# A change to a kernel

A Trainium2 kernel in raw Bass. Each change is traced through the code before it is run; then its result is given, and at the end why.

## The inputs

From the reference program:

~~~python
D_MODEL = 1024
BATCH = 1
SEQ = 256
DEPTH = 1
CHUNK = 64
Q_BLOCK = 128
HEAD_DIM = 64
D_MIX = D_MODEL
SB_HEADS = 8
SB_WIDTH = SB_HEADS * HEAD_DIM
RW_WIDTH = D_MIX - SB_WIDTH
RW_HEADS = RW_WIDTH // HEAD_DIM
DECAY_LORA = 64
AAA_LORA = 64
GATE_LORA = 128
RW_PROJ = 3 * RW_WIDTH + DECAY_LORA + AAA_LORA + GATE_LORA
PROJ_WIDTH = 3 * SB_WIDTH + RW_PROJ
D_FF = 2816
FFN_HALF = 0.5
RMS_EPS = 1e-6
LNX_EPS = 64e-5
GRID_W = 64
CTX_LEN = 256
EPS = 1e-6
N_HEADS = 8
HEAD_DIM_2 = D_MODEL // 16
QK_W = N_HEADS * 2 * HEAD_DIM_2
V_W = N_HEADS * 2 * HEAD_DIM_2
ATTN_SCALE = HEAD_DIM_2 ** -0.5
ROT_FREQS = HEAD_DIM_2 // 4
ROPE_BASE = 10000.0
LAMBDA_STD = 0.1
F_GROUPS = 4
F_GROUP_DIM = D_MODEL // 8
F_W = F_GROUPS * F_GROUP_DIM
Q_OFF = 0
K_OFF = Q_OFF + QK_W
V_OFF = K_OFF + QK_W
F_OFF = V_OFF + V_W
GA_OFF = F_OFF + F_W
GF_OFF = GA_OFF + D_MODEL
PROJ_W = GF_OFF + D_MODEL
N_GROUPS = 4
EXPERTS_PER_GROUP = 4
N_EXPERTS = N_GROUPS * EXPERTS_PER_GROUP
def setup_inputs(seed=0):
    out = dict(first_inputs(seed))
    for name, value in second_inputs(seed + 1).items():
        if name != "x":
            out[name + "_2"] = value
    return out
def setup_inputs(seed=0):
    import zlib
    import numpy as np
    out = dict(_drawn_inputs(seed))
    spreads = {}
    factors = {'sb_q_norm': 3.624,
     'sb_k_norm': 3.914,
     'rw_w2': 5.597,
     'rw_a0': 3.681,
     'rw_k_k': 4.615,
     'rw_k_a': 3.308,
     'rw_ln_w': 3.91,
     'rw_ln_b': 8.0,
     'norm_ffn2': 3.319,
     'b_mod_2': 3.524,
     'norm1_g_2': 8.0,
     'norm2_g_2': 6.545,
     'lam_q1_2': 64.0,
     'lam_k1_2': 64.0,
     'lam_q2_2': 5.192,
     'lam_k2_2': 4.702,
     'subln_g_2': 8.0,
     'b_router_group_2': 8.0,
     'b_router_expert_2': 8.0,
     'final_g_2': 8.106}
    for name, (base, spread) in spreads.items():
        noise = np.random.default_rng([zlib.crc32(name.encode()), seed]).standard_normal(out[name].shape)
        drawn = base * np.exp(spread * noise) if base else spread * noise
        out[name] = __import__('jax').numpy.asarray(drawn.astype(out[name].dtype))
    for name, factor in factors.items():
        out[name] = (out[name] * factor).astype(out[name].dtype)
    return out
~~~

## The kernel

This version passes the check below. Parts that the changes do not touch are left out, as marked.

~~~python
from contextlib import ExitStack
import numpy as np
import concourse.bass as bass
from concourse import mybir
P = 128
F32 = mybir.dt.float32
F32R = mybir.dt.float32r
U32 = mybir.dt.uint32
ACT = mybir.ActivationFunctionType
ALU = mybir.AluOpType
AX_X = mybir.AxisListType.X
T = 256
TT = T // P
D = 1024
# ... lines 15 to 17 left out
HD = 64
CH = 64
# ... lines 20 to 39 left out
def constant_table():
    c = np.zeros((P, N_CONST), np.float64)
    def put(name, a):
        at, n = CONSTS[name]
# ... lines 44 to 50 left out
    strict = (i[:, None] < i[None, :]) * 1.0
# ... lines 52 to 69 left out
    kn = 2 * np.pi * (np.outer(tok, tok) % T) / T
# ... lines 71 to 99 left out
    for name, (at, n) in VEC_AT.items():
# ... lines 101 to 110 left out
    for name, (at, n) in ROW_AT.items():
# ... lines 112 to 116 left out
def build(nc, a, out):
    ctx = ExitStack()
    with ctx:
# ... lines 120 to 140 left out
        for what, count, tags in (("ss", 2, ("n1", "n2", "n3", "ctx", "n4", "n5", "n6")),
                                  ("root", 2, ("n1", "n2", "n3", "ctx", "n4", "n5", "n6")),
                                  ("scaled", 2, ("n1", "n2", "n3", "ctx", "n4", "n5")),
                                  ("turned", 4, ("n1", "n2", "n3", "ctx", "n4", "n5")),
                                  ("cols_a", 4, ("ctx", "n4", "n5")),
                                  ("cols_v", 4, ("ctx", "n4", "n5")),
# ... lines 147 to 151 left out
        for group, events in shared.items():
# ... lines 153 to 156 left out
        def S(name):
            group = base.get(name, (name, 0))[0]
            if group not in sems:
                sems[group] = ctx.enter_context(nc.semaphore(group))
            return sems[group]
        def W(name, n):
            before = base.get(name, (name, 0))[1]
            return S(name), n + before if before else n
        def sb(name, shape):
            return ctx.enter_context(nc.sbuf_tensor(name, shape, F32))
# ... lines 167 to 180 left out
        ps = ctx.enter_context(nc.psum_tensor("ps", [P, 8, 512], F32))
        def C(name):
            at, n = CONSTS[name]
            return cst[:, at:at + n]
        def V(name, i=0):
            at, _ = VEC_AT[name]
            return vec[:, at + i:at + i + 1]
        def A(blk, n=1024, off=0):
            return arena[:, blk * 1024 + off:blk * 1024 + off + n]
# ... lines 190 to 193 left out
        ident, ones, head_mean = C("ident"), C("ones"), C("head_mean")
        def slot(n):
            return ring[:, (n % RING) * SLOT:(n % RING + 1) * SLOT]
        def cols(n):
# ... lines 198 to 280 left out
        kk, sq, kf = tiles(13), tiles(14), tiles(15)
        arz = A(16, 4096).rearrange("p (q k c j n) -> p q k c j n", q=2, k=4, c=NCH, j=2)
        b_bar, k_bar, bonus = tiles(20), tiles(21), tiles(22)
        vz = A(0, 2048).rearrange("p (q t n) -> p q t n", q=2, t=TT)
        b_tok = A(13).rearrange("p (t n) -> p t n", t=TT)
        k_tok = A(10).rearrange("p (t n) -> p t n", t=TT)
        ab_t, rb_t, ak_t, rk_t = (A(j).rearrange("p (i n) -> p i n", n=CH) for j in (6, 7, 8, 9))
# ... lines 288 to 295 stand in the diff
            return ap.rearrange("p (b two n) -> p b two n", two=2, n=2 ** level)[:, :, odd, :]
        def blocks_of_8(ap, level, odd):
            return ap.rearrange("p i (b two n) -> p i b two n", two=2, n=2 ** level)[:, :, :, odd, :]
        level_a = [A(j).rearrange("p (i n) -> p i n", n=CH) for j in (20, 21)]
        rhs_z, u_z = (A(j).rearrange("p (q n) -> p q n", q=2) for j in (20, 21))
# ... lines 301 to 330 left out
        past = CONSTS["causal"][0] + P
# ... lines 332 to 348 left out
        EPS_COL, LNX_COL = C("eps")[:, 0:1], C("eps")[:, 1:2]
        def banks(b0):
            return ps[:, b0:b0 + 2, :].rearrange("p b (f n) -> p (b f) n", f=2)
# ... lines 352 to 361 left out
        def _(sp):
# ... lines 363 to 390 left out
            for i in range(24):
                vec_, part = divmod(i, 4)
# ... lines 393 to 411 left out
            def expert_pair(e0, it, first=False):
                def load_expert(m, src):
# ... lines 414 to 421 left out
                    sp.dma_start(exp_slot(m).rearrange("p (k n) -> p k n", k=src.shape[1]), src).then_inc(
# ... lines 423 to 433 left out
            sp.dma_start(gb[:, 0, :], a["rows"][:, 0:D].broadcast_to([P, D])).then_inc(S("final_gain"), 16)
            with sp.Fori(1, E // 2 - 1) as pair:
                expert_pair(pair * 2, pair)
# ... lines 437 to 445 left out
        def _(pool):
# ... lines 447 to 449 left out
            c0 = VEC_AT["c_2"][0]
            for r in range(2):
                pool.tensor_copy(c_pad[:, :, r], vec[:, c0 + 8 * r:c0 + 8 * r + 8]).then_inc(S("c_padded"), 1)
            pool.wait_ge(*W("w_used", N_FFN1 + 3 * FFC))
            pool.memset(r_scan, 1.0).then_inc(S("reset_ones"), 1)
# ... lines 455 to 465 stand in the diff
                        pool.wait_ge(*W("tt_added", 2 * (level - 2) + t + 1))
                    s8 = slice(8 * t, 8 * t + 8)
                    pool.tensor_tensor(level_a[level % 2][:, s8, :], ab_t[:, s8, :],
                                       C("levels")[:, level * CH:(level + 1) * CH].unsqueeze(1).broadcast_to(
                                           [P, 8, CH]), ALU.mult).then_inc(S("level_a"), 1)
            pool.wait_ge(*W("inv_x", 12))
# ... lines 472 to 474 left out
            for j in range(4):
                gates = mod_rows.rearrange("p (v n) -> p v n", n=256)[32 * j:32 * j + 1, 2:6:3, :]
                pool.tensor_tensor(gates, gates, gate_bias[32 * j:32 * j + 1, :, :], ALU.add).then_inc(
# ... lines 478 to 485 left out
        def _(pe):
# ... lines 487 to 490 left out
            def mm(out_, lhsT, rhs, start=True, stop=True, group=False):
                return pe.matmul(out_, lhsT, rhs, start=start, stop=stop, skip_group_check=group)
# ... lines 493 to 503 left out
            def mm3(out_, w, h, start=True, stop=True, group=False):
                for i, j in ((0, 0), (1, 0), (0, 1)):
                    m = pe.matmul(out_, w[i], h[j], start=start and i + j == 0, stop=stop and j == 1,
                                  skip_group_check=group)
                return m
            def ffn(n0, tag):
                def half(n, bank, it, first=False):
# ... lines 511 to 564 left out
            def mod_part(i):
                vec_, part = divmod(i, 4)
                weight(N_WMOD + i)
                if i == 0:
                    pe.wait_ge(*W("c_padded", 2))
                    pe.wait_ge(*W("gram_k_masked", 8))
                if i == 16:
                    pe.wait_ge(*W("mod_kept", 1))
                w = slot(N_WMOD + i).rearrange("p (k n) -> p k n", k=2)
                at_ = 256 * (vec_ % 2)
                for k in range(2):
                    for j in range(4):
                        m = mm(ps[32 * j:32 * j + 32, 6 + vec_ // 2 % 2, at_:at_ + 256], c_pad[:, 2 * part + k, :],
                               w[:, k, 256 * j:256 * j + 256], start=part == 0 and k == 0,
                               stop=part == 3 and k == 1, group=True)
                m.then_inc(S("w_used"), 1)
            def mod_turned():
# ... lines 582 to 587 left out
                for q, vec_ in enumerate(MOD_VECTORS[2:]):
                    by_four = mod_rows[:, 256 * vec_:256 * (vec_ + 1)].rearrange("p (n k) -> p k n", k=4)
# ... lines 590 to 620 left out
            def four(b0, f, sem):
                for k in range(4):
                    m = f(ps[:, b0 + k // 2, (k % 2) * T:(k % 2 + 1) * T], k)
                    if k % 2:
                        m.then_inc(S(sem), 1)
# ... lines 626 to 640 left out
            four(6, lambda o, k: mm(o, head_mean, sq[:, k, :]), "kk_ms")
# ... lines 642 to 645 left out
            four(4, lambda o, k: mm(o, head_mean, bonus[:, k, :]), "bonus_sum")
# ... lines 647 to 656 left out
            four(4, lambda o, k: mm(o, head_mean, sb_sq_q[:, k, :]), "q_ms")
# ... lines 658 to 667 left out
            four(6, lambda o, k: mm(o, head_mean, sb_sq_k[:, k, :]), "k_ms")
# ... lines 669 to 682 left out
            gram(b_bar, 0, 0, "gram_b")
            gram(b_bar, 1, 2, "gram_b")
            pe.wait_ge(*W("q_ready", 1))
            pe.wait_ge(*W("kn", 1))
            pe.wait_ge(*W("k_tok", 2))
            pe.wait_ge(*W("b_tok", 2))
# ... lines 689 to 749 stand in the diff
                            m = mm(ps[half, bank, h * CH:(h + 1) * CH], w[half, i, :], r[half, i, :])
                        else:
                            m = mm(ps[half, bank, h * CH // 2:(h + 1) * CH // 2], w[half, i, :],
                                   blocks_of(r[half, i, :], level, int(what == "tt")))
                m.then_inc(S("inv_" + what), 1)
            for level in range(6):
                for t in range(TT):
# ... lines 757 to 770 stand in the diff
                    if level < 5:
                        pe.wait_ge(*W("t_added", 2 * level + t))
                        inv(level, t, "t")
                    pe.wait_ge(*W("tt_added", 2 * level + t))
                    inv(level, t, "tt")
            for c in range(NCH):
                t, base = c // 2, (c % 2) * CH
                rows_ = slice(base, base + CH)
# ... lines 779 to 781 left out
                for h in range(8):
                    o = ps[rows_, 0, h * CH:(h + 1) * CH]
                    if c:
                        mm(o, arz[:, h % 2, h // 2, c, 0, :], state[:, c % 2, h // 2, :], stop=False)
                    m = mm(o, ak_t[:, 8 * t + h, :], vz[:, c % 2, t, h * HD:(h + 1) * HD], start=c == 0)
                m.then_inc(S("rec_rhs"), 1)
                mod_part(16 + 2 * c)
                pe.wait_ge(*W("rhs_kept", c + 1))
                for h in range(8):
                    m = mm(ps[rows_, 1, h * CH:(h + 1) * CH], inv_tt[:, 8 * t + h, :],
                           rhs_z[:, c % 2, h * HD:(h + 1) * HD])
                m.then_inc(S("rec_u"), 1)
                mod_part(17 + 2 * c)
# ... lines 795 to 797 left out
                if c < NCH - 1:
                    for h in range(8):
                        o = ps[(h % 2) * HD:(h % 2 + 1) * HD, 4, (h // 2) * HD:(h // 2 + 1) * HD]
                        mm(o, b_tok[:, t, h * HD:(h + 1) * HD], u_z[:, c % 2, h * HD:(h + 1) * HD], stop=False)
                        m = mm(o, k_tok[:, t, h * HD:(h + 1) * HD], vz[:, c % 2, t, h * HD:(h + 1) * HD],
# ... lines 803 to 806 left out
                for h in range(8):
                    o = ps[(h % 2) * HD:(h % 2 + 1) * HD, 2 + c % 2, (h // 2) * CH:(h // 2 + 1) * CH]
                    if c:
                        mm(o, state[:, c % 2, h // 2, :], arz[:, h % 2, h // 2, c, 1, :], stop=False)
                    mm(o, u_z[:, c % 2, h * HD:(h + 1) * HD], rb_t[:, 8 * t + h, :], start=c == 0, stop=False)
                    m = mm(o, vz[:, c % 2, t, h * HD:(h + 1) * HD], rk_t[:, 8 * t + h, :], start=False)
                m.then_inc(S("rec_y"), 1)
            pe.wait_ge(*W("y_kept", 4))
            four(0, lambda o, k: mm(o, head_mean, y_rw[:, k, :]), "y_mean")
# ... lines 816 to 872 left out
            def scores(h):
                pe.wait_ge(*W("roped_q", 4))
                pe.wait_ge(*W("roped_k", 4))
                for t in range(TT):
                    if h:
                        pe.wait_ge(*W("att_p", 2 * (2 * (h - 1) + t + 1)))
                    for i in range(2):
                        rows_ = slice(i * HD, (i + 1) * HD)
# ... lines 881 to 1095 left out
        def _(act):
            def f(out_, in_, func, **kw):
                return act.activation(out_, in_, func, **kw)
            def fetch(func):
                f(small[:, 70:71], EPS_COL, func)
            def norm(tag):
                for t in range(TT):
# ... lines 1103 to 1108 left out
                    f(rstd[:, t:t + 1], ssum[:, t:t + 1], ACT.Sqrt, scale=1.0 / D, bias=EPS_COL).then_inc(
                        S(tag + "_root"), 1)
            def norm_cols(tag, gain, shift=None, b0=0, c=1):
                for k in range(4, 8):
                    act.wait_ge(*W(tag + "_turned", k // 2 + 1))
                    f(hall[:, c, k, :], ps[:, b0 + k // 2, (k % 2) * T:(k % 2 + 1) * T], ACT.Identity,
                      scale=gain(k), bias=shift(k) if shift else 0.0).then_inc(S(tag + "_cols_a"), 1)
            def norm_cols_hi(tag, gain):
                for k in range(KT):
                    act.wait_ge(*W(tag + "_turned", k // 2 + 1))
                    f(h_hi[:, k, :], ps[:, 4 + k // 2, (k % 2) * T:(k % 2 + 1) * T], ACT.Copy,
                      scale=gain(k)).then_inc(S(tag + "_hi"), 1)
# ... lines 1121 to 1162 left out
            def high_in(j):
                n = N_WIN + j
                act.wait_ge(*W(f"w_in_slot{n % RING}", 16 * (n // RING + 1)))
                f(win_hi(j), cols(n), ACT.Copy).then_inc(S("win_hi"), 1)
# ... lines 1167 to 1177 left out
            def copy_out(j):
                act.wait_ge(*W("w_used", N_WIN + j + 1))
                bank = ps[:, j % 4, :].rearrange("p (f n) -> p f n", f=2)
# ... lines 1181 to 1192 left out
                f(o, bank, ACT.Copy).then_inc(S("win_copied"), 1)
# ... lines 1194 to 1199 left out
            for k in range(4):
                act.wait_ge(*W("lora_w", k // 2 + 1))
                f(sig_w[:, k, :], ps[:, 4 + k // 2, (k % 2) * T:(k % 2 + 1) * T], ACT.Sigmoid,
                  bias=V("rw_w0", k)).then_inc(S("sig_w"), 1)
            for k in range(4):
                act.wait_ge(*W("lora_a", k // 2 + 1))
                f(av[:, k, :], ps[:, 6 + k // 2, (k % 2) * T:(k % 2 + 1) * T], ACT.Sigmoid,
                  bias=V("rw_a0", k)).then_inc(S("sig_a"), 1)
            copy_out(2)
            act.wait_ge(*W("cum", 1))
            f(w_in_, cum, ACT.Exp, scale=-DECAY).then_inc(S("decays"), 1)
            f(w_inv, cum, ACT.Exp, scale=DECAY).then_inc(S("decays"), 1)
            act.wait_ge(*W("cum", 2))
            f(w_ex, sig_w, ACT.Exp, scale=-DECAY).then_inc(S("decays"), 1)
# ... lines 1214 to 1219 left out
            f(sq, kk, ACT.Square).then_inc(S("kk_sq"), 1)
# ... lines 1221 to 1228 left out
            f(sq, banks(6), ACT.Sqrt, scale=float(HD)).then_inc(S("kk_norm"), 1)
# ... lines 1230 to 1244 left out
            f(sb_sq_q, banks(4), ACT.Sqrt, bias=EPS_COL).then_inc(S("q_root"), 1)
            copy_out(10)
            act.wait_ge(*W("win_copied", 11))
            f(sb_sq_k, kn, ACT.Square).then_inc(S("k_sq"), 1)
# ... lines 1249 to 1253 left out
            f(sb_sq_k, banks(6), ACT.Sqrt, bias=EPS_COL).then_inc(S("k_root"), 1)
            copy_out(12)
            act.wait_ge(*W("arz", 4))
            for t in range(TT):
                act.wait_ge(*W("k_turned", t + 1))
                f(k_tok[:, t, :], ps[:, 6 + t, :], ACT.Copy).then_inc(S("k_tok"), 1)
            bias_at = ROW_AT["b_mod_2"][0]
            gate_rows = a["rows"][:, bias_at:bias_at + 6 * D].rearrange("o (g v n) -> o g v n", g=2, v=3)
# ... lines 1262 to 1305 stand in the diff
                    act.wait_ge(*W("inv_x", i + 1))
                    if level > 1:
                        act.wait_ge(*W("inv_tt", i - 3))
                        act.wait_ge(*W("inv_t", i - 3))
                    f(inv_x[:, 8 * t:8 * t + 8, :], ps[:, t, :].rearrange("p (i n) -> p i n", n=CH),
                      ACT.Copy).then_inc(S("x_kept"), 1)
            keep_mod(1)
            for c in range(NCH):
                rows_ = slice((c % 2) * CH, (c % 2 + 1) * CH)
                act.wait_ge(*W("rec_rhs", c + 1))
                act.wait_ge(*W("u_zero", 1))
                f(rhs_z[rows_, c % 2, :], ps[rows_, 0, :], ACT.Copy).then_inc(S("rhs_kept"), 1)
# ... lines 1318 to 1321 left out
            for j in range(2):
                act.wait_ge(*W("y_centred", j + 1))
                f(sq[:, 2 * j:2 * j + 2, :], y_c[:, 2 * j:2 * j + 2, :], ACT.Square).then_inc(S("y_sq"), 1)
            act.wait_ge(*W("y_var", 2))
            f(y_n, banks(2), ACT.Sqrt, bias=LNX_COL).then_inc(S("y_root"), 1)
# ... lines 1327 to 1337 left out
            norm_cols_hi("n3", lambda k: V("norm_ffn2", k))
            for t in range(TT):
# ... lines 1340 to 1342 left out
                f(small[:, 24 + t:25 + t], small[:, 22 + t:23 + t], ACT.Sqrt, scale=1.0 / D,
                  bias=EPS_COL).then_inc(S("ctx_root"), 1)
            def mod(j, k):
                return modc[:, 8 * j + k:8 * j + k + 1]
            def ctx_columns():
                act.wait_ge(*W("mod_cols", 3))
                act.wait_ge(*W("ctx_turned", 4))
                for k in range(4, 8):
                    f(ctx_h[:, k, :], ps[:, 4 + k // 2, (k % 2) * T:(k % 2 + 1) * T], ACT.Identity,
                      scale=mod(5, k), bias=mod(4, k)).then_inc(S("ctx_cols_a"), 1)
# ... lines 1353 to 1372 left out
            def keep_product(j):
# ... lines 1374 to 1383 left out
                elif j < 12:
                    f(v_all[:, :, (j - 8) * 256:(j - 7) * 256], banks(b0), ACT.Copy).then_inc(S("w2_copied"), 1)
# ... lines 1386 to 1392 left out
            def attend(h):
                for t in range(TT):
# ... lines 1395 to 1398 left out
                    for i in range(2):
                        f(probs[n % 4][:, i, :], ps[:, 4 + 2 * t + i, :], ACT.Exp, scale=HD ** -0.5,
                          bias=small[:, 28 + 2 * t + i:29 + 2 * t + i],
# ... lines 1402 to 1413 left out
            f(small[:, 32:34], ps[:, 1, 0:2], ACT.Exp).then_inc(S("lam_exp"), 1)
# ... lines 1415 to 1437 left out
            f(heads_rms, heads_ss, ACT.Sqrt, scale=1.0 / P, bias=EPS_COL).then_inc(S("heads_root"), 1)
# ... lines 1439 to 1443 left out
            def heads_high(j):
                act.wait_ge(*W("heads_turned", j + 1))
                f(heads_hi[:, 2 * j:2 * j + 2, :], halves(4 + j), ACT.Copy, scale=small[:, 44:45]).then_inc(
# ... lines 1447 to 1475 left out
            for t in range(TT):
# ... lines 1477 to 1479 left out
                f(rstd[:, t:t + 1], ssum[:, t:t + 1], ACT.Sqrt, scale=1.0 / D, bias=EPS_COL).then_inc(
# ... lines 1481 to 1488 left out
            for t in range(TT):
                act.wait_ge(*W("n5_inv", t + 1))
                f(xn[:, t, :].rearrange("q (c k p) -> q c k p", c=2, k=4),
                  x[:, t, :].rearrange("q (c p k) -> q c k p", c=2, k=4), ACT.Copy,
                  scale=rstd[:, t:t + 1]).then_inc(S("n5_scaled"), 1)
            fetch(ACT.Exp)
            act.wait_ge(*W("route_max", 1))
            f(rt(7, 8), rt(6, 8), ACT.Exp).then_inc(S("route_exp"), 1)
            act.wait_ge(*W("route_diff", 1))
            f(rt(9, 2), rt(24, 2), ACT.Exp).then_inc(S("route_exp"), 1)
            act.wait_ge(*W("rounds", 1))
            n_r = act.value_load(n_rounds[0:1, 0:1].bitcast(U32), min_val=1, max_val=4)
            def select():
                for k in range(4, 8):
                    f(h_sel[:, k, :], ps[:, 3, (k - 4) * P:(k - 3) * P], ACT.Identity, scale=mod(3, k),
                      bias=mod(2, k)).then_inc(S("h_sel_a"), 1)
# ... lines 1505 to 1515 left out
            for h in range(2):
                for t in range(TT):
# ... lines 1518 to 1522 left out
                    if h == 0:
                        f(half_mean[:, t:t + 1], halves_ss[:, t:t + 1], ACT.Identity, scale=1.0 / D,
                          bias=EPS_COL).then_inc(S("n6_mean"), 1)
                    else:
                        act.wait_ge(*W("n6_mean", t + 1))
                        f(rstd[:, t:t + 1], halves_ss[:, 2 + t:3 + t], ACT.Sqrt, scale=1.0 / D,
                          bias=half_mean[:, t:t + 1]).then_inc(S("n6_root"), 1)
        @block.vector
        def _(v):
            steps = [0]
            def link(ins):
                steps[0] += 1
                ins.then_inc(S("v_step"), 1)
                v.wait_ge(*W("v_step", steps[0]))
            stt, ts, tt = v.scalar_tensor_tensor, v.tensor_scalar, v.tensor_tensor
            def norm_rows(tag):
                for t in range(TT):
# ... lines 1540 to 1545 left out
                    ts(o, src, rstd[:, t:t + 1], None, ALU.mult).then_inc(S(tag + "_scaled"), 1)
# ... lines 1547 to 1564 left out
            def add_rows(tag, used, scale):
                tile_0_of = {"x1_done": 1, "x2_done": 2, "x3_done": 3}
                for t in range(TT):
                    v.wait_ge(*(W("w_used", used) if t else W("tile_0", tile_0_of[tag])))
                    for h in range(2):
                        s = slice(h * 512, (h + 1) * 512)
                        stt(x[:, t, s], ps[:, 4 + 2 * t + h, :], scale, x[:, t, s], ALU.mult, ALU.add).then_inc(
# ... lines 1572 to 1603 left out
            ts(mu_rest, vec[:, VEC_AT["rw_mu"][0]:VEC_AT["rw_mu"][0] + 14], -1.0, 1.0, ALU.mult, ALU.add).then_inc(
# ... lines 1605 to 1609 left out
            def mod_columns():
                for q, r, j, gain in ((0, 0, 0, None), (0, 1, 4, None), (1, 0, 1, "norm1_g_2"),
# ... lines 1612 to 1626 left out
                    if gain:
                        g0 = VEC_AT[gain][0]
                        link(m)
                        stt(c_, c_, 1.0, vec[:, g0:g0 + 8], ALU.add, ALU.mult).then_inc(S("mod_cols"), 1)
# ... lines 1631 to 1640 left out
            ts(small[:, 20:21], V("sb_q_norm"), 0.125, None, ALU.mult).then_inc(S("q_gain"), 1)
# ... lines 1642 to 1655 left out
            v.tensor_tensor_scan(cum.rearrange("p k n -> p (k n)"), r_scan, sig_w.rearrange("p k n -> p (k n)"),
                                 0.0, ALU.mult, ALU.add).then_inc(S("cum"), 1)
# ... lines 1658 to 1662 left out
            for k in range(4):
                ts(kk[:, k, :], xk[:, k, :], V("rw_k_k", k), None, ALU.mult).then_inc(S("kk_raw"), 1)
# ... lines 1665 to 1674 left out
            for k in range(4):
                m = stt(bonus[:, k, :], xr[:, k, :], V("rw_r_k", k), kf[:, k, :], ALU.mult, ALU.mult)
            m.then_inc(S("bonus_prod"), 1)
            v.wait_ge(*W("kk_norm", 1))
            link(ts(sq, sq, 1e-12, None, ALU.max))
            link(v.reciprocal(sq, sq))
            stt(kk, kk, 1.0, sq, ALU.mult, ALU.mult).then_inc(S("kk_unit"), 1)
# ... lines 1682 to 1691 left out
            for j, src, scale, w in ((0, kk, "neg_half", w_ex), (1, xr, "half", w_in_)):
                for q in range(2):
                    stt(arz[:, q, :, :, j, :].rearrange("p k c n -> p (k c) n"), chunks(src),
                        C(scale)[:, q:q + 1], chunks(w), ALU.mult, ALU.mult).then_inc(S("arz"), 1)
# ... lines 1696 to 1700 left out
            stt(bonus, banks(4), float(HD), xv, ALU.mult, ALU.mult).then_inc(S("bonus_v"), 1)
# ... lines 1702 to 1705 left out
            stt(q_sb, q_raw, small[:, 20:21], sb_sq_q, ALU.mult, ALU.mult).then_inc(S("q_ready"), 1)
            v.wait_ge(*W("arz", 4))
            for t in range(TT):
                v.wait_ge(*W("v_turned", t + 1))
                for q in range(2):
                    ts(vz[:, q, t, :], ps[:, 6 + t, :], C("half")[:, q:q + 1], None, ALU.mult).then_inc(
# ... lines 1712 to 1714 left out
            stt(kn, kn, V("sb_k_norm"), sb_sq_k, ALU.mult, ALU.mult).then_inc(S("kn"), 1)
            v.wait_ge(*W("w_end", 1))
            for sem, ab, rb, b0 in (("gram_b", ab_t, rb_t, 0), ("gram_k", ak_t, rk_t, 4)):
                for j in range(4):
                    v.wait_ge(*W(sem, j + 1))
                    src = ps[:, b0 + j, :].rearrange("p (i w n) -> p i w n", w=2, n=CH)
# ... lines 1721 to 1748 stand in the diff
                v.wait_ge(*W("inv_x", t + 1))
                tt(inv_t[:, s8, :], inv_t[:, s8, :], ps[:, t, :].rearrange("p (i n) -> p i n", n=CH),
                   ALU.add).then_inc(S("t_added"), 1)
                tt(inv_tt[:, s8, :], inv_tt[:, s8, :], level_a[0][:, s8, :], ALU.add).then_inc(S("tt_added"), 1)
            for level in range(1, 6):
                for t in range(TT):
                    i = 2 * level + t
                    s8 = slice(8 * t, 8 * t + 8)
# ... lines 1757 to 1767 stand in the diff
            for c in range(NCH):
                rows_ = slice((c % 2) * CH, (c % 2 + 1) * CH)
                v.wait_ge(*W("rec_u", c + 1))
                v.wait_ge(*W("u_zero", 1))
                v.tensor_copy(u_z[rows_, c % 2, :], ps[rows_, 1, :]).then_inc(S("u_kept"), 1)
                if c < NCH - 1:
                    v.wait_ge(*W("rec_state", c + 1))
                    sums = ps[:, 4, 0:256].rearrange("p (k n) -> p k n", k=4)
                    if c:
                        v.wait_ge(*W("rec_y", c))
                        link(tt(state_sum, sums, state[:, c % 2, :, :], ALU.add))
                        sums = state_sum
                    tt(state[:, (c + 1) % 2, :, :], sums, w_end[:, :, c].unsqueeze(2).broadcast_to([P, 4, HD]),
# ... lines 1781 to 1785 left out
            for k in range(4):
                m = ts(bonus[:, k, :], bonus[:, k, :], V("rw_ln_b", k), None, ALU.add)
# ... lines 1788 to 1791 left out
            for k in range(4):
                m = stt(y_c[:, k, :], y_c[:, k, :], V("rw_ln_w", k), g_rw[:, k, :], ALU.mult, ALU.mult)
# ... lines 1794 to 1797 left out
            tt(mix[1], y_n, bonus, ALU.add).then_inc(S("rw_out"), 1)
# ... lines 1799 to 1805 left out
            norm_cols_lo("n3", lambda k: V("norm_ffn2", k))
            for t in range(TT):
                v.wait_ge(*W("ctx_root", t + 1))
                link(v.reciprocal(small[:, 24 + t:25 + t], small[:, 24 + t:25 + t]))
                ts(ctx_x[:, t, :], ctx_x[:, t, :], small[:, 24 + t:25 + t], None, ALU.mult).then_inc(
# ... lines 1811 to 1813 left out
            def ctx_columns():
                v.wait_ge(*W("mod_cols", 3))
                v.wait_ge(*W("ctx_turned", 4))
                for k in range(4):
                    ts(ctx_h[:, k, :], ps[:, 4 + k // 2, (k % 2) * T:(k % 2 + 1) * T], mod(5, k), mod(4, k), ALU.mult,
                       ALU.add).then_inc(S("ctx_cols_v"), 1)
# ... lines 1820 to 1832 left out
            ts(small[:, 44:45], V("subln_g_2"), 1.0 - LAM_INIT, None, ALU.mult).then_inc(S("head_gain"), 1)
            swap = list(range(16, 32)) + list(range(16))
            wide = lambda name: C(name).unsqueeze(1).broadcast_to([P, 2, T])
            for j in range(8):
# ... lines 1837 to 1844 left out
                if j < 4:
                    tt(k_all[:, 2 * j:2 * j + 2, T:2 * T], rope_raw[g], rope_sh[g], ALU.add).then_inc(
# ... lines 1847 to 1849 left out
                else:
                    tt(q_all[:, 2 * (j - 4):2 * (j - 4) + 2, :], rope_raw[g], rope_sh[g], ALU.add).then_inc(
# ... lines 1852 to 1856 left out
            def row_max(n):
# ... lines 1858 to 1861 left out
                ts(small[:, 28 + 2 * t:30 + 2 * t], mx, -HD ** -0.5, None, ALU.mult).then_inc(S("att_max"), 1)
            def combine(n):
# ... lines 1864 to 1873 left out
                stt(o, probs[n % 4][:, 1, :], s_[:, 1:2], o, ALU.mult, ALU.add).then_inc(S("att_a"), 1)
# ... lines 1875 to 1896 left out
            by_head = heads_rms.rearrange("p (t h) -> p t h", t=TT)
            for j in range(4):
                pair = heads[:, :, 2 * j:2 * j + 2, :]
# ... lines 1900 to 1912 left out
            for c in range(2):
                v.wait_ge(*W("w_used", N_FO + c + 1))
                tt(y_mix[:, 4 * c:4 * c + 4, :], gf[:, 4 * c:4 * c + 4, :], banks(2 * c), ALU.mult).then_inc(
# ... lines 1916 to 1918 left out
            for c in range(4):
# ... lines 1920 to 1924 left out
                tt(y_mix[:, s2, :], y_mix[:, s2, :], ga[:, s2, :], ALU.add).then_inc(S("y_mix"), 1)
# ... lines 1926 to 1936 left out
            tt(shift_sum[0:1, :], shift_sum[0:1, :], row_f[:, 1024:1044], ALU.add).then_inc(S("route_shift"), 1)
            for t in range(TT):
                v.wait_ge(*(W("w_used", N_O2 + 4) if t else W("tile_0", 4)))
                for h in range(2):
                    s = slice(h * 512, (h + 1) * 512)
                    link(tt(gated[:, t, s], ps[:, 2 * t + h, :], gb[:, 0, s], ALU.mult))
                    tt(x[:, t, s], x[:, t, s], gated[:, t, s], ALU.add).then_inc(S("x4_done"), 1)
# ... lines 1944 to 2016 left out
            tt(rt(4), rt(13), rt(16), ALU.add).then_inc(S("chosen"), 1)
            v.tensor_reduce(r1(24), g8(8), AX_X, ALU.add).then_inc(S("route_diff"), 1)
# ... lines 2019 to 2024 left out
            tt(tab(pos_tab, 0), turned(rt(20)), turned(rt(21)), ALU.add).then_inc(S("tables"), 1)
# ... lines 2026 to 2039 left out
            def select():
                for k in range(4):
                    ts(h_sel[:, k, :], ps[:, 2, k * P:(k + 1) * P], mod(3, k), mod(2, k), ALU.mult,
                       ALU.add).then_inc(S("h_sel_v"), 1)
# ... lines 2044 to 2054 left out
            for r in range(1, 4):
                ts(tab(pos_tab, r), tab(pos_tab, 0), -float(SLOTS * r), None, ALU.add).then_inc(S("tables"), 1)
            ts(pos_tab[:, 128:136], C("iota")[:, 0:8], 0.0, None, ALU.mult).then_inc(S("tables"), 1)
# ... lines 2058 to 2071 left out
            ts(gate_tab[:, 128:136], C("iota")[:, 0:8], 0.0, None, ALU.mult).then_inc(S("tables"), 1)
# ... lines 2073 to 2111 left out
~~~

## The check

Each version is built for the chip and then run in the instruction-level simulator with its race detector on. The run must end, and the outputs must be finite and agree with the reference within bounds. A version can fail by a data race, a semaphore race, a deadlock, NaN or inf, wrong values, a read of memory that it has not written, or a refusal by the build. The simulator fills memory that was never written with NaN and refuses most reads of bytes that still belong to an earlier tile. The race detector takes semaphore waits and drains, with what follows from them, as order. Queue order serves between TensorE's matmuls and transposes, except in the row-tile case below; on another engine it does not order a compute instruction's write after an earlier compute instruction's read, whatever the distance. It also counts as data races, when nothing orders them, two engines on one PSUM bank and 32-partition quadrant, reads included; two matmuls from different row tiles of one tiling mode into one bank and quadrant; and two Pool instructions in which different Q7 cores both read or both write the same 16 partitions, the cores being counted from each operand's start partition. A wait on an engine's compute instruction covers its earlier compute instructions. Most reads of SBUF or PSUM bytes last written under another tensor's name are refused, padding included.

## Change 1, to the kernel above

~~~diff
--- before.py
+++ after.py
@@ -288,8 +288,10 @@
         q_raw, kn = tiles(23), tiles(24)
         v_sb = A(25).rearrange("p (t n) -> p t n", t=TT)
         q_sb = tiles(4)
-        sb_e, sb_sp, sb_att = ([A(j, 768).rearrange("p (h n) -> p h n", h=2) for j in js]
-                               for js in ((23, 20), (11, 21), (15, 3)))
+        sb_a = A(2, 2048).rearrange("p (g h q n) -> p g h q n", g=2, h=2, q=2)
+        sb_b = A(5).rearrange("p (h k n) -> p h k n", h=2, k=4)
+        z_a = ps[:, 2:6, :].rearrange("p (g h) (q n) -> p g h q n", g=2, q=2)
+        z_b = ps[:, 0:2, :].rearrange("p h (k n) -> p h k n", k=4)
         mix = [tiles(26), tiles(2)]
         inv_t, inv_tt, inv_x = (A(j).rearrange("p (i n) -> p i n", n=CH) for j in (23, 11, 15))
         def blocks_of(ap, level, odd):
@@ -455,11 +457,11 @@
             pool.wait_ge(*W("reset_ones", 1))
             pool.memset(r_scan.rearrange("p (c n) -> p c n", n=CH)[:, :, 0:1], 0.0).then_inc(S("reset_mask"), 1)
             pool.wait_ge(*W("gram_b_masked", 8))
-            pool.wait_ge(*W("sb_sum", 4))
             for m in (inv_t, inv_tt):
                 pool.tensor_copy(m, C("eye_st").unsqueeze(1).broadcast_to([P, 16, CH])).then_inc(S("inv_init"), 1)
-            pool.wait_ge(*W("sb_expo", 4))
             for level in range(6):
+                if level == 1:
+                    pool.wait_ge(*W("gram_k", 4))
                 for t in range(TT):
                     if level >= 2:
                         pool.wait_ge(*W("inv_x", 2 * (level - 2) + t + 1))
@@ -689,61 +691,57 @@
             gram(k_bar, 0, 4, "gram_k")
             gram(k_bar, 1, 6, "gram_k")
             def sb_scores(p):
-                g = p % 2
-                if p < 2:
-                    pe.wait_ge(*W("gram_b_masked", 4 * (p + 1)))
-                else:
-                    pe.wait_ge(*W("sb_expo", p - 1))
+                g, q = divmod(p, 2)
+                if q == 0:
+                    pe.wait_ge(*(W("gram_k_masked", 4) if g else W("gram_b_masked", 8)))
                 for h in range(2):
                     rows_ = slice(h * HD, (h + 1) * HD)
-                    mm(ps[:, 2 * g + h, 0:256], kn[rows_, p, 0:P], q_sb[rows_, p, :], group=True)
+                    mm(z_a[:, g, h, q, :], kn[rows_, p, 0:P], q_sb[rows_, p, :], start=q == 0, group=True)
                 for h in range(2):
                     rows_ = slice(h * HD, (h + 1) * HD)
-                    m = mm(ps[:, 2 * g + h, 256:384], kn[rows_, p, P:T], q_sb[rows_, p, P:T], start=False,
-                           group=True)
+                    m = mm(z_b[:, h, p, :], kn[rows_, p, P:T], q_sb[rows_, p, P:T], start=p == 0, group=True)
                 m.then_inc(S("sb_z"), 1)
-            def sb_sums(p):
-                g = p % 2
-                pe.wait_ge(*W("sb_sp", p + 1))
-                for h in range(2):
-                    sp_ = sb_sp[g][:, h, :]
-                    mm(ps[:, 2 * g + h, 0:256], C("neg_tri"), sp_[:, 0:256], start=False, group=True)
-                    mm(ps[:, 2 * g + h, 128:256], C("neg_ones"), sp_[:, 256:384], start=False, group=True)
-                    m = mm(ps[:, 2 * g + h, 256:384], C("neg_tri"), sp_[:, 256:384], start=False, group=True)
-                m.then_inc(S("sb_sum"), 1)
-            def sb_values(p):
-                g = p % 2
-                pe.wait_ge(*W("sb_att", p + 1))
-                if p == 0:
-                    pe.wait_ge(*W("gram_k_masked", 4))
-                for h in range(2):
-                    o = ps[h * HD:(h + 1) * HD, 4 + p // 2, (p % 2) * T:(p % 2 + 1) * T]
-                    v_ = v_sb[:, :, (2 * p + h) * HD:(2 * p + h + 1) * HD]
-                    mm(o, v_[:, 0, :], sb_att[g][:, h, 0:256], group=True)
-                    m = mm(o[:, P:T], v_[:, 1, :], sb_att[g][:, h, 256:384], start=False, group=True)
+            def sb_sums_a(g):
+                for q in range(2):
+                    pe.wait_ge(*W("sb_sp", 3 * g + q + 1))
+                    for h in range(2):
+                        mm(z_a[:, g, h, q, :], C("neg_tri"), sb_a[:, g, h, q, :], start=False, group=True)
+            def sb_sums_b(g):
+                pe.wait_ge(*W("sb_sp", 3 * g + 3))
+                for q in range(2):
+                    for h in range(2):
+                        sp_ = sb_b[:, h, 2 * g + q, :]
+                        mm(z_a[:, g, h, q, P:T], C("neg_ones"), sp_, start=False, group=True)
+                        m = mm(z_b[:, h, 2 * g + q, :], C("neg_tri"), sp_, start=False, group=True)
+                    m.then_inc(S("sb_sum"), 1)
+            def sb_values(g):
+                for q in range(2):
+                    p = 2 * g + q
+                    pe.wait_ge(*W("sb_att", 3 * g + 3))
+                    for h in range(2):
+                        o = ps[h * HD:(h + 1) * HD, 2 + g, q * T:(q + 1) * T]
+                        v_ = v_sb[:, :, (2 * p + h) * HD:(2 * p + h + 1) * HD]
+                        mm(o, v_[:, 0, :], sb_a[:, g, h, q, :], group=True)
+                        m = mm(o[:, P:T], v_[:, 1, :], sb_b[:, h, p, :], start=False, group=True)
                 m.then_inc(S("sb_o"), 1)
-            sb_scores(0)
-            sb_scores(1)
-            for i in range(6):
+            for p in range(4):
+                sb_scores(p)
+            for i in range(5):
                 mod_part(i)
-            for p in range(4):
-                sb_sums(p)
-                mod_part((6, 7, 10, 11)[p])
-                if p >= 1:
-                    sb_values(p - 1)
-                if p + 2 < 4:
-                    sb_scores(p + 2)
-                if p == 1:
-                    mod_part(8)
-                    mod_part(9)
-            sb_values(3)
-            pe.wait_ge(*W("sbo_sq", 2))
-            four(2, lambda o, k: mm(o, head_mean, sq[:, k, :]), "sbo_ms")
+            sb_sums_a(0)
+            mod_part(5)
+            sb_sums_b(0)
+            mod_part(6)
+            sb_sums_a(1)
+            sb_sums_b(1)
+            mod_part(7)
+            sb_values(0)
+            sb_values(1)
             def inv(level, t, what):
                 for h in range(8):
                     i = 8 * t + h
-                    w, r, bank = {"x": (level_a[level % 2], inv_t, t), "t": (inv_tt, inv_x, 2),
-                                  "tt": (inv_x, inv_tt, 3)}[what]
+                    w, r, bank = {"x": (level_a[level % 2], inv_t, t), "t": (inv_tt, inv_x, 4),
+                                  "tt": (inv_x, inv_tt, 5)}[what]
                     for q in range(2):
                         half = slice(q * CH, (q + 1) * CH)
                         if what == "x":
@@ -757,14 +755,19 @@
                     pe.wait_ge(*W("level_a", 2 * level + t + 1))
                     if level == 0:
                         pe.wait_ge(*W("inv_init", 2))
-                        pe.wait_ge(*W("sb_expo", 4))
+                        pe.wait_ge(*W("sb_expo", 6))
                     else:
                         pe.wait_ge(*W("t_added", 2 * level + t - 1))
                     inv(level, t, "x")
                 if level == 0:
+                    pe.wait_ge(*W("sbo_sq", 2))
+                    four(4, lambda o, k: mm(o, head_mean, sq[:, k, :]), "sbo_ms")
+                    mod_part(8)
+                    mod_part(9)
                     pe.wait_ge(*W("sbo_root", 1))
-                if level >= 2:
-                    mod_part(10 + level)
+                else:
+                    for i in ((10,), (11,), (12,), (13,), (14, 15))[level - 1]:
+                        mod_part(i)
                 for t in range(TT if level else 0):
                     pe.wait_ge(*W("x_kept", 2 * level + t - 1))
                     pe.wait_ge(*W("tt_added", 2 * level + t - 1))
@@ -1262,44 +1265,44 @@
             for j in range(4):
                 act.dma_start(gate_bias[32 * j:32 * j + 1, :, :],
                               gate_rows[:, :, 2, 256 * j:256 * (j + 1)]).then_inc(S("gate_bias"), 16)
-            def sb_exp(p):
-                g = p % 2
-                z = ps[:, 2 * g:2 * g + 2, 0:384]
-                act.wait_ge(*W("sb_z", p + 1))
-                if p == 0:
-                    act.wait_ge(*W("gram_k", 4))
-                if p >= 2:
-                    act.wait_ge(*W("sb_sp", p - 1))
-                f(sb_e[g], z, ACT.Abs).then_inc(S("sb_abs"), 1)
-                act.wait_ge(*W("sb_abs", p + 1))
-                f(sb_e[g], sb_e[g], ACT.Exp, scale=-1.0).then_inc(S("sb_exp"), 1)
-            def sb_log(p):
-                g = p % 2
-                act.wait_ge(*W("sb_exp", p + 1))
-                f(sb_e[g], sb_e[g], ACT.Ln, bias=1.0).then_inc(S("sb_ln"), 1)
-            def sb_weights(p):
-                g = p % 2
-                act.wait_ge(*W("sb_expo", p + 1))
-                f(sb_att[g], sb_att[g], ACT.Exp).then_inc(S("sb_att"), 1)
+            def sb_exp(g):
+                act.wait_ge(*W("sb_abs", 2 * g + 1))
+                f(sb_a[:, g], sb_a[:, g], ACT.Exp, scale=-1.0).then_inc(S("sb_exp"), 1)
+                act.wait_ge(*W("sb_abs", 2 * g + 2))
+                pair = sb_b[:, :, 2 * g:2 * g + 2, :]
+                f(pair, pair, ACT.Exp, scale=-1.0).then_inc(S("sb_exp"), 1)
+            def sb_log(g):
+                act.wait_ge(*W("sb_exp", 2 * g + 1))
+                for q in range(2):
+                    one = sb_a[:, g, :, q, :]
+                    f(one, one, ACT.Ln, bias=1.0).then_inc(S("sb_ln"), 1)
+                act.wait_ge(*W("sb_exp", 2 * g + 2))
+                pair = sb_b[:, :, 2 * g:2 * g + 2, :]
+                f(pair, pair, ACT.Ln, bias=1.0).then_inc(S("sb_ln"), 1)
+            def sb_weights(g):
+                for q in range(2):
+                    act.wait_ge(*W("sb_expo", 3 * g + q + 1))
+                    one = sb_a[:, g, :, q, :]
+                    f(one, one, ACT.Exp).then_inc(S("sb_att"), 1)
+                act.wait_ge(*W("sb_expo", 3 * g + 3))
+                pair = sb_b[:, :, 2 * g:2 * g + 2, :]
+                f(pair, pair, ACT.Exp).then_inc(S("sb_att"), 1)
             def keep_mod(b):
                 act.wait_ge(*W("w_used", N_WMOD + 8 * (b + 1)))
                 f(mod_rows[:, 512 * b:512 * (b + 1)], ps[:, 6 + b % 2, :], ACT.Copy).then_inc(S("mod_kept"), 1)
-            for p in range(4):
-                if p >= 2:
-                    sb_weights(p - 2)
-                sb_exp(p)
-                if p % 2:
-                    sb_log(p - 1)
-                    sb_log(p)
-            sb_weights(2)
-            sb_weights(3)
+            sb_exp(0)
+            sb_exp(1)
+            sb_log(0)
+            sb_log(1)
+            sb_weights(0)
+            sb_weights(1)
             for j in range(2):
-                act.wait_ge(*W("sb_o", 2 * j + 2))
-                f(sq[:, 2 * j:2 * j + 2, :], ps[:, 4 + j, :].rearrange("p (f n) -> p f n", f=2),
+                act.wait_ge(*W("sb_o", j + 1))
+                f(sq[:, 2 * j:2 * j + 2, :], ps[:, 2 + j, :].rearrange("p (f n) -> p f n", f=2),
                   ACT.Square).then_inc(S("sbo_sq"), 1)
             keep_mod(0)
             act.wait_ge(*W("sbo_ms", 2))
-            f(kn, banks(2), ACT.Sqrt, bias=EPS_COL).then_inc(S("sbo_root"), 1)
+            f(kn, banks(4), ACT.Sqrt, bias=EPS_COL).then_inc(S("sbo_root"), 1)
             for level in range(1, 6):
                 for t in range(TT):
                     i = 2 * level + t
@@ -1721,28 +1724,41 @@
                     for w, o, mask in ((0, ab, "strict"), (1, rb, "incl")):
                         tt(o[:, 4 * j:4 * j + 4, :], src[:, :, w, :],
                            C(mask).unsqueeze(1).broadcast_to([P, 4, CH]), ALU.mult).then_inc(S(sem + "_masked"), 1)
-            both = lambda name: C(name).unsqueeze(1).broadcast_to([P, 2, 384])
-            def sb_softplus(p):
-                g = p % 2
-                v.wait_ge(*W("sb_ln", p + 1))
-                link(stt(sb_sp[g], ps[:, 2 * g:2 * g + 2, 0:384], 0.0, sb_e[g], ALU.max, ALU.add))
-                tt(sb_sp[g], sb_sp[g], both("causal"), ALU.mult).then_inc(S("sb_sp"), 1)
-            def sb_exponent(p):
-                g = p % 2
-                v.wait_ge(*W("sb_sum", p + 1))
-                if p >= 2:
-                    v.wait_ge(*W("sb_o", p - 1))
-                stt(sb_att[g], ps[:, 2 * g:2 * g + 2, 0:384], 0.0, both("causal_add"), ALU.min,
-                    ALU.add).then_inc(S("sb_expo"), 1)
-            for p in (0, 2):
-                sb_softplus(p)
-                sb_softplus(p + 1)
-                sb_exponent(p)
-                sb_exponent(p + 1)
+            strict, add = C("causal")[:, 0:P], C("causal_add")
+            twice = lambda m: m.unsqueeze(1).broadcast_to([P, 2, m.shape[1]])
+            by_four = lambda m: m.unsqueeze(1).unsqueeze(1).broadcast_to([P, 2, 2, P])
+            def sb_size(g):
+                v.wait_ge(*W("sb_z", 2 * g + 2))
+                z, zb, pair = z_a[:, g], z_b[:, :, 2 * g:2 * g + 2, :], sb_b[:, :, 2 * g:2 * g + 2, :]
+                ts(sb_a[:, g], z, 0.0, None, ALU.abs_max).then_inc(S("sb_abs"), 1)
+                ts(pair, zb, 0.0, None, ALU.abs_max).then_inc(S("sb_abs"), 1)
+            def sb_softplus(g):
+                for q in range(2):
+                    v.wait_ge(*W("sb_ln", 3 * g + q + 1))
+                    one = sb_a[:, g, :, q, :]
+                    link(stt(one, z_a[:, g, :, q, :], 0.0, one, ALU.max, ALU.add))
+                    tt(one[:, :, 0:P], one[:, :, 0:P], twice(strict), ALU.mult).then_inc(S("sb_sp"), 1)
+                v.wait_ge(*W("sb_ln", 3 * g + 3))
+                pair = sb_b[:, :, 2 * g:2 * g + 2, :]
+                link(stt(pair, z_b[:, :, 2 * g:2 * g + 2, :], 0.0, pair, ALU.max, ALU.add))
+                tt(pair, pair, by_four(strict), ALU.mult).then_inc(S("sb_sp"), 1)
+            def sb_exponent(g):
+                for q in range(2):
+                    v.wait_ge(*W("sb_sum", 2 * g + q + 1))
+                    stt(sb_a[:, g, :, q, :], z_a[:, g, :, q, :], 0.0, twice(add[:, 0:T]), ALU.min,
+                        ALU.add).then_inc(S("sb_expo"), 1)
+                stt(sb_b[:, :, 2 * g:2 * g + 2, :], z_b[:, :, 2 * g:2 * g + 2, :], 0.0,
+                    by_four(add[:, T:T + P]), ALU.min, ALU.add).then_inc(S("sb_expo"), 1)
+            sb_size(0)
+            sb_size(1)
+            sb_softplus(0)
+            sb_softplus(1)
+            sb_exponent(0)
+            sb_exponent(1)
             def sb_out(k):
                 v.wait_ge(*W("sbo_root", 1))
                 link(v.reciprocal(kn[:, k, :], kn[:, k, :]))
-                stt(mix[0][:, k, :], banks(4)[:, k, :], V("sb_out_norm", k), kn[:, k, :], ALU.mult,
+                stt(mix[0][:, k, :], banks(2)[:, k, :], V("sb_out_norm", k), kn[:, k, :], ALU.mult,
                     ALU.mult).then_inc(S("sb_out"), 1)
             for t in range(TT):
                 s8 = slice(8 * t, 8 * t + 8)
@@ -1757,11 +1773,11 @@
                     if level < 5:
                         v.wait_ge(*W("inv_t", i - 1))
                         cols = blocks_of_8(inv_t[:, s8, :], level, 0)
-                        tt(cols, cols, ps[:, 2, 0:256].rearrange("p (i b n) -> p i b n", i=8, n=2 ** level),
+                        tt(cols, cols, ps[:, 4, 0:256].rearrange("p (i b n) -> p i b n", i=8, n=2 ** level),
                            ALU.add).then_inc(S("t_added"), 1)
                     v.wait_ge(*W("inv_tt", i - 1))
                     cols = blocks_of_8(inv_tt[:, s8, :], level, 1)
-                    tt(cols, cols, ps[:, 3, 0:256].rearrange("p (i b n) -> p i b n", i=8, n=2 ** level),
+                    tt(cols, cols, ps[:, 5, 0:256].rearrange("p (i b n) -> p i b n", i=8, n=2 ** level),
                        ALU.add).then_inc(S("tt_added"), 1)
                 if level < 5:
                     sb_out(level - 1)
~~~

### Trace

1. The hunks in order:
 - Buffers: `sb_a` = blocks 2-3 and `sb_b` = block 5 replace `sb_e`, `sb_sp`, `sb_att`. `z_a` is PSUM banks 2-5 (bank 2+2g+h, columns 256q). `z_b` is banks 0-1 (bank h, columns 128k).
 - Pool: the waits on `sb_sum` and `sb_expo` go; a wait on `gram_k` 4 comes at level 1.
 - PE scores, sums, values: regrouped by pair g; counts of `sb_sp`, `sb_att`, `sb_o` change; inverse outputs move to banks 4 and 5.
 - PE inverse loop: `sb_expo` 6, `sbo_ms` into banks 4-5, mod parts 8-15 redistributed.
 - ACT: Abs removed, Exp/Ln/Exp in place, squares from banks 2-3, root from banks 4-5.
 - Vector: `sb_size` with `abs_max`, softplus and exponent in place, `sb_out` from banks 2-3, inverse adds from banks 4-5.

2. Buffers. `sb_a` first gets bytes from `sb_size`, whose `ts(sb_a[:, g], z, ...)` covers h, q and all 256 columns; `sb_b` gets k = 2g, 2g+1. Each is written before ACT reads it. `q_sb` is block 4, `kn` block 24 and `v_sb` block 25, so no overlap there. Earlier users of blocks 2, 3 and 5 are in left-out lines, and no fault is rested on them.

3. Pool. Are `level_a` writes early? Level 0 writes block 20, which was `b_bar`; `gram_b_masked` 8 implies all four `gram_b` increments, hence its reads are done. Level 1 writes block 21, which was `k_bar`; the new `pool.wait_ge(*W("gram_k", 4))` covers it. `inv_t` is block 23, formerly `q_raw`. Vector's `q_ready` instruction precedes its `gram_b_masked` ones, and a wait on an engine's compute instruction covers its earlier compute instructions. These close.

4. Accumulate bits. For p=0, `start=q == 0` clears banks 2 and 3, and `start=p == 0` clears banks 0 and 1. For p=1 `start` is False; the bits in the new columns are clear, so it overwrites, as the Trainium skill's PSUM page states for a write where the bit is clear. p=2 clears banks 4 and 5, and writes k=2 of banks 0-1 with clear bits. The later sums use start=False on set bits and add. The h=0 row tile writes only banks 0, 2, 4 and h=1 only banks 1, 3, 5, so row tiles do not meet in a bank. The values are right.

5. Score waits. p=0 waits on `gram_b_masked` 8, so banks 0-3 have been read by vector. p=1 adds no wait. p=2 waits on `gram_k_masked` 4, that is j = 0 and 1, so banks 4 and 5 are free. p=3 adds no wait. Can the p=2 matmuls meet vector in banks 0-1?

6. Vector after the masks runs `sb_size(0)`: `v.wait_ge(*W("sb_z", 2 * g + 2))` is sb_z ≥ 2, met when p=1 finishes. It then reads `z_a[:, 0]` (banks 2-3) and `z_b[:, :, 0:2, :]` (banks 0-1, all quadrants).
 PE after p=1 goes to `sb_scores(2)`, whose only wait is `gram_k_masked` 4. Vector issues that increment before `sb_size(0)`, so the wait says nothing of the `abs_max` reads. PE then writes `mm(z_b[:, h, p, :], ..., start=p == 0, group=True)` with p=2: bank h, columns 256-383. p=3 follows with columns 384-511.
 Vector reads columns 0-255 of bank 0 and PE writes columns 256-511 of bank 0, on the same four quadrants. Is there any ordering path? From PE to vector only sb_z 2, which is before p=2; from vector to PE only the mask counts, which are before the read. `mod_part(0)` waits on `gram_k_masked` 8 but comes after p=3. None exists. The columns are disjoint, but the Trainium skill's PSUM page says a different address in the same bank and quadrant still collides, and asks for guarding by bank × quadrant. The check counts this as a data race. This is a failure.

7. Is it repeated further on? PE's `sb_sums_b(0)` waits on `sb_sp` 3, met by the end of `sb_softplus(0)`. It writes `z_b[:, h, 0..1, :]`, banks 0-1. Vector goes straight to `sb_softplus(1)`, whose third part reads `z_b[:, :, 2:4, :]`, banks 0-1, after sb_ln 6. ACT's `sb_log(1)` depends on `sb_exp` and `sb_abs`, not on `sb_sum`. Nothing orders these two: a second conflict.

8. `sb_sums_b` increments `sb_sum` inside the q loop. `sb_exponent(0)` with q=0 waits sb_sum ≥ 1 and reads `z_a[:, 0, :, 0, :]`, banks 2-3. PE's q=1 pass writes `z_a[:, 0, h, 1, P:T]` in banks 2-3 right after that increment. Vector has no wait for it before the read: a third conflict. `sb_sums_b(1)` writing banks 0-1 can also meet `sb_exponent(0)`'s `z_b` read, since it waits only on `sb_sp` 6.

9. Counts. `sb_abs`: 2 per g, and ACT waits 2g+1, 2g+2. `sb_exp`: 2 per g. `sb_ln`, `sb_sp`, `sb_expo`, `sb_att`: 3 per g, and the waits 3g+q+1 and 3g+3 agree. `sb_sum` reaches 4; `sb_o` is one per g and reaches 2, and ACT waits j+1. Each semaphore has one incrementing engine, and no cycle shows: sizes need scores, scores need masks, sums need softplus, values need weights, weights need exponents. No deadlock there.

10. Values and later banks. `sb_values(0)` needs `sb_att` 3, which needs `sb_expo` 3, so bank 2 has been read; `sb_values(1)` on bank 3 also follows those. The sum matmuls for g=1 touch banks 4-5 and 0-1, so they do not disturb them. `inv(0, t, "x")` on banks 0-1 waits on `sb_expo` 6. `sbo_ms` on banks 4-5 waits on `sbo_sq` 2, which follows every exponent. `inv` into banks 4-5 waits on `sbo_root` 1. `keep_mod(0)` reads bank 6 while mod parts 8-15 use bank 7. These close.

11. Arithmetic and legality. max(|z|, 0) = |z|, so the softplus formula keeps its form. Masking only columns 0:P of `one`, and all of `pair`, matches the old three-part mask if columns P:2P of `causal` are ones; the table body is left out. `stt` takes one PSUM input and one SBUF input, inside the skill's limit of one PSUM tensor input for VectorE. Each matmul output stays inside one bank.

12. The first fault met is step 6: the PE scores for p=2 and 3 write banks 0-1 with no order against vector's `sb_size(0)` read of those banks. Steps 7 and 8 give further conflicts in the same stage. The formulas and counts otherwise agree, so the forecast is a data race by PSUM bank conflict.

Verdict before the run: it fails with a data race (chance of passing: 4 in 100).

### Result

The version was refused by the build.

~~~text
AssertionError: scalar_tensor_tensor: in1 lowers to [[3894, 128], [0, 2], [0, 2], [1, 128]], which has 3 free dimensions of more than one element; the compiler back end takes at most two besides the partition dimension (contiguous dimensions merge: slice or rearrange the operand so that they do, or issue one scalar_tensor_tensor per outer index) (the compiler back end: "ScalarTensorTensor instruction requires 2D or 3D inputs")
  line 2125, in kernel: build(nc, aps, out)
  line 1533, in build: @block.vector
  line 1756, in _: sb_exponent(0)
  line 1750, in sb_exponent: stt(sb_b[:, :, 2 * g:2 * g + 2, :], z_b[:, :, 2 * g:2 * g + 2, :], 0.0,
~~~

## Trying a fix

The message names the last `stt` in `sb_exponent(0)`: its in1, `by_four(add[:, T:T + P])`, lowers to `[0, 2], [0, 2], [1, 128]` after the partition pair `[3894, 128]`. The two zero-step dimensions do not merge with the columns, so three free dimensions remain where two are allowed. Change 1 brought that line. One `stt` per q with `twice` supplies two dimensions; only the last may increment `sb_expo`, keeping three per g. The `tt` with `by_four` was already accepted. Behind the refusal stand the bank conflicts of steps 6 to 8. `sb_sums_a` has one too: after `sb_sp` 1 it writes banks 2-3 while softplus q=1 reads them. Waiting at each phase's end separates PE from vector: `sb_z` 4, `sb_sp` 3g+2 and 6, `sb_sum` 2g+2 and 4.

~~~diff
--- before.py
+++ after.py
@@ -704,9 +704,9 @@
             def sb_sums_a(g):
                 for q in range(2):
-                    pe.wait_ge(*W("sb_sp", 3 * g + q + 1))
+                    pe.wait_ge(*W("sb_sp", 3 * g + 2))
                     for h in range(2):
                         mm(z_a[:, g, h, q, :], C("neg_tri"), sb_a[:, g, h, q, :], start=False, group=True)
             def sb_sums_b(g):
-                pe.wait_ge(*W("sb_sp", 3 * g + 3))
+                pe.wait_ge(*W("sb_sp", 6))
                 for q in range(2):
                     for h in range(2):
@@ -1729,5 +1729,5 @@
             by_four = lambda m: m.unsqueeze(1).unsqueeze(1).broadcast_to([P, 2, 2, P])
             def sb_size(g):
-                v.wait_ge(*W("sb_z", 2 * g + 2))
+                v.wait_ge(*W("sb_z", 4))
                 z, zb, pair = z_a[:, g], z_b[:, :, 2 * g:2 * g + 2, :], sb_b[:, :, 2 * g:2 * g + 2, :]
                 ts(sb_a[:, g], z, 0.0, None, ALU.abs_max).then_inc(S("sb_abs"), 1)
@@ -1745,9 +1745,11 @@
             def sb_exponent(g):
                 for q in range(2):
-                    v.wait_ge(*W("sb_sum", 2 * g + q + 1))
+                    v.wait_ge(*W("sb_sum", 2 * g + 2))
                     stt(sb_a[:, g, :, q, :], z_a[:, g, :, q, :], 0.0, twice(add[:, 0:T]), ALU.min,
                         ALU.add).then_inc(S("sb_expo"), 1)
-                stt(sb_b[:, :, 2 * g:2 * g + 2, :], z_b[:, :, 2 * g:2 * g + 2, :], 0.0,
-                    by_four(add[:, T:T + P]), ALU.min, ALU.add).then_inc(S("sb_expo"), 1)
+                v.wait_ge(*W("sb_sum", 4))
+                for k in range(2 * g, 2 * g + 2):
+                    m = stt(sb_b[:, :, k, :], z_b[:, :, k, :], 0.0, twice(add[:, T:T + P]), ALU.min, ALU.add)
+                m.then_inc(S("sb_expo"), 1)
             sb_size(0)
             sb_size(1)
~~~

Each operand of the split `stt` has two free dimensions, and `sb_expo` still reaches 6. Scores end before `sb_size` reads, softplus reads end before sums write banks 0-1, and all sums end before `z_b` is read again. None of the later waits needs a phase behind it, so no deadlock is expected. The remaining risk is earlier users of blocks 2, 3, 5 and 11 in left-out lines, where Pool now starts earlier; a pass is more likely than not. Chance of passing: 77 in 100.

The patched version was refused by the build.

~~~text
DOES NOT COMPILE: (TensorScalarPtr: I-8222)Source Kernel "kernel:"File "kernel.py",line 1733 [INTERNAL_ERROR] [NCC_IXCG864] ISA check failed
 6# 0x0000560BEDD5859B in bin/walrus_driver
[cut]
~~~

### A second try, on top of the first

The first fault is gone: no `scalar_tensor_tensor` is refused, and a fault that it hid now shows, before any simulation of the waits. The back end fails an ISA check on a `TensorScalarPtr` at line 1733; the end of the message is cut. The earlier refusal put the `stt` of `sb_exponent` at line 1750; seventeen lines above it stands `ts(sb_a[:, g], z, 0.0, None, ALU.abs_max)`, which change 1 added. Other printed `ts` calls use `mult`, `add` or `max`, and some read PSUM, so `abs_max` is the likely offender. The `ts(pair, ...)` below has the same slip. A repair can keep the size on vector in accepted operations: max(z, 0) - z/2 is |z|/2, and the two Exp calls then take scale -2. Merging q and n keeps two free dimensions.

~~~diff
--- before.py
+++ after.py
@@ -1268,8 +1268,8 @@
             def sb_exp(g):
                 act.wait_ge(*W("sb_abs", 2 * g + 1))
-                f(sb_a[:, g], sb_a[:, g], ACT.Exp, scale=-1.0).then_inc(S("sb_exp"), 1)
+                f(sb_a[:, g], sb_a[:, g], ACT.Exp, scale=-2.0).then_inc(S("sb_exp"), 1)
                 act.wait_ge(*W("sb_abs", 2 * g + 2))
                 pair = sb_b[:, :, 2 * g:2 * g + 2, :]
-                f(pair, pair, ACT.Exp, scale=-1.0).then_inc(S("sb_exp"), 1)
+                f(pair, pair, ACT.Exp, scale=-2.0).then_inc(S("sb_exp"), 1)
             def sb_log(g):
                 act.wait_ge(*W("sb_exp", 2 * g + 1))
@@ -1731,6 +1731,9 @@
                 v.wait_ge(*W("sb_z", 4))
                 z, zb, pair = z_a[:, g], z_b[:, :, 2 * g:2 * g + 2, :], sb_b[:, :, 2 * g:2 * g + 2, :]
-                ts(sb_a[:, g], z, 0.0, None, ALU.abs_max).then_inc(S("sb_abs"), 1)
-                ts(pair, zb, 0.0, None, ALU.abs_max).then_inc(S("sb_abs"), 1)
+                za, sa = (m.rearrange("p h q n -> p h (q n)") for m in (z, sb_a[:, g]))
+                link(ts(sa, za, 0.0, None, ALU.max))
+                stt(sa, za, -0.5, sa, ALU.mult, ALU.add).then_inc(S("sb_abs"), 1)
+                link(ts(pair, zb, 0.0, None, ALU.max))
+                stt(pair, zb, -0.5, pair, ALU.mult, ALU.add).then_inc(S("sb_abs"), 1)
             def sb_softplus(g):
                 for q in range(2):
~~~

Both replacements use operation forms that stand elsewhere in the kernel, with one PSUM input each, and `link` orders the second after the first. Halving and doubling leave the argument of Exp at -|z|, and `sb_abs` still counts 2 per g. What remains open is the simulator's view of the waits from the first try and of blocks 2, 3, 5 and 11, whose earlier users stand partly in left-out lines. A pass is more likely than not. Chance of passing: 75 in 100.

The patched version passed the check.

The pass shows that the patched version builds and clears the race detector; it was not run on a chip. The patch cures the faults and keeps the regrouping and the sizes on vector. It spends an extra vector instruction per size and one more per `sb_exponent`. It gives up the overlap of `sb_size(0)` with later scores and of `sb_sums_b(0)` with `sb_softplus(1)`. Some of these waits also hold back accesses that meet no conflict, such as the `z_a` read of `sb_size(0)` in banks 2-3. The operation and the merged operand changed together, so `abs_max` remains the likely offender, and no wait was tested alone.

## Why change 1 failed

The build's rule decides the first stop: each `scalar_tensor_tensor` operand may keep two free dimensions after merging. The limit is the message's. Before the change, `both` broadcast each mask to `[P, 2, 384]`, which kept to it.

The second stop is an ISA check on the `tensor_scalar` that took the sizes. The runs bear out that this form is refused and that `max` followed by a `stt` is accepted; that the operation `abs_max` is at fault is likely. Before the change ScalarE took the sizes with `ACT.Abs`.

The PSUM rule comes third: two engines on one bank and quadrant need an order even at different columns, as the Trainium skill's PSUM page says. Earlier each p kept its scores in banks 2g and 2g+1, with g = p % 2, so waits counted by p separated PE from its readers. Now all four p share banks 0-1 in `z_b`, and the two p of a pair share their two banks in `z_a`, so such waits no longer suffice. The patch waits for whole phases instead.

On a chip. The build refuses this version, so no program exists and nothing reaches a chip.

The trace in hindsight. Step 11 went wrong. It called `stt` legal after looking only at the number of PSUM inputs and at whether each matmul output stays in one bank, and never wrote out the free dimensions of `by_four(add[:, T:T + P])`. It also judged `abs_max` by its arithmetic alone and did not ask whether the back end takes the instruction.

The conflicts of steps 6 to 8 stand up on the code, but no run showed them, since both refusals come before the simulator. Step 12 named a data race as the outcome without settling whether the version would build, so that forecast was false. The trace also passed over `sb_sums_a`, whose q=0 matmuls follow `sb_sp` 1 while softplus q=1 still reads the same banks. The patched version orders all of these and passed with the race detector on.

To carry over. When a change adds a `scalar_tensor_tensor` or reshapes one of its operands, by broadcast or by slicing, write out the step and count of each operand separately and merge what is contiguous. One operand that keeps three free dimensions stops the build before any race can show. Check likewise any operation that no other line of the kernel uses in that instruction.
